# A change to a kernel

A Trainium2 kernel in Tile. Each change is traced through the code before it is run; then its result is given, and at the end why.

## The inputs

From the reference program:

~~~python
D_MODEL = 1024
BATCH = 1
SEQ = 512
DEPTH = 1
GRID_W = 64
CTX_LEN = 256
EPS = 1e-6
N_MOD = 6
MLA_V = 128
MLA_HEADS = D_MODEL // MLA_V
MLA_NOPE = 128
MLA_ROPE = 64
MLA_QK = MLA_NOPE + MLA_ROPE
MLA_Q_RANK = 3 * D_MODEL // 4
MLA_KV_RANK = D_MODEL // 4
MLA_WIDTH = MLA_HEADS * MLA_V
ROPE_BASE = 10000.0
Q_BLOCK = 128
HG_DK = 128
HG_HEADS = D_MODEL // HG_DK
HG_DV = D_MODEL // HG_HEADS
HG_FDIM = HG_HEADS * HG_DK
HG_WIDTH = HG_HEADS * HG_DV
HG_CHUNK = 64
N_EXPERTS = 32
TOP_K = 4
D_EXPERT = D_MODEL
SWIGLU_LIMIT = 7.0
SWIGLU_ALPHA = 1.702
MOE_BLOCK = 128
IN_SPLITS = (MLA_Q_RANK, MLA_KV_RANK + MLA_ROPE, HG_FDIM, HG_FDIM, HG_FDIM, HG_WIDTH, HG_WIDTH, D_MODEL, D_MODEL)
D_IN = MLA_Q_RANK + MLA_KV_RANK + MLA_ROPE + 3 * HG_FDIM + 2 * HG_WIDTH + 2 * D_MODEL
kernel_name = 'hybrid_mla_hgrn2_moe_diffusion_block'
_drawn_inputs = setup_inputs
def setup_inputs(seed: int = 0) -> dict:
    key = jax.random.key(seed)
    ks = jax.random.split(key, 24)
    f32 = jnp.float32
    nrm = lambda k, shape, scale: jax.random.normal(k, shape, f32) * scale
    gain = lambda k, shape: 1.0 + 0.02 * jax.random.normal(k, shape, f32)
    return {
        'x': nrm(ks[0], (BATCH, SEQ, D_MODEL), 1.0),
        'c': nrm(ks[1], (BATCH, D_MODEL), 1.0),
        'ctx': nrm(ks[2], (BATCH, CTX_LEN, D_MODEL), 1.0),
        'c_ctx': nrm(ks[3], (D_MODEL,), 1.0),
        'w_mod': nrm(ks[4], (DEPTH, D_MODEL, N_MOD * D_MODEL), 0.5 * D_MODEL ** -0.5),
        'b_mod': nrm(ks[5], (DEPTH, N_MOD * D_MODEL), 0.02),
        'norm_mix_g': gain(ks[6], (DEPTH, D_MODEL)),
        'w_in': nrm(ks[7], (DEPTH, D_MODEL, D_IN), D_MODEL ** -0.5),
        'mla_q_norm_g': gain(ks[8], (DEPTH, MLA_Q_RANK)),
        'w_q_b': nrm(ks[9], (DEPTH, MLA_Q_RANK, MLA_HEADS * MLA_QK), MLA_Q_RANK ** -0.5),
        'mla_kv_norm_g': gain(ks[10], (DEPTH, MLA_KV_RANK)),
        'w_kv_b': nrm(ks[11], (DEPTH, MLA_KV_RANK, MLA_HEADS * (MLA_NOPE + MLA_V)), MLA_KV_RANK ** -0.5),
        'hg_lb_logits': nrm(ks[12], (2, DEPTH + 1, HG_FDIM), 1.0),
        'hg_norm_g': gain(ks[13], (DEPTH, HG_DV)),
        'w_out': nrm(ks[14], (DEPTH, D_MODEL, D_MODEL), D_MODEL ** -0.5),
        'norm_ffn_g': gain(ks[15], (DEPTH, D_MODEL)),
        'w_router': nrm(ks[16], (DEPTH, D_MODEL, N_EXPERTS), D_MODEL ** -0.5),
        'b_router': nrm(ks[17], (DEPTH, N_EXPERTS), 0.01),
        'w_gate_up': nrm(ks[18], (DEPTH, N_EXPERTS, D_MODEL, 2 * D_EXPERT), D_MODEL ** -0.5),
        'b_gate_up': nrm(ks[19], (DEPTH, N_EXPERTS, 2 * D_EXPERT), 0.01),
        'w_down': nrm(ks[20], (DEPTH, N_EXPERTS, D_EXPERT, D_MODEL), D_EXPERT ** -0.5),
        'b_down': nrm(ks[21], (DEPTH, N_EXPERTS, D_MODEL), 0.01),
        'final_norm_g': gain(ks[22], (D_MODEL,)),
    }
def setup_inputs(seed=0):
    import zlib
    import numpy as np
    out = dict(_drawn_inputs(seed))
    spreads = {}
    factors = {'ctx': 4.152,
     'norm_mix_g': 7.195,
     'mla_q_norm_g': 8.0,
     'w_q_b': 2.748,
     'mla_kv_norm_g': 8.0,
     'hg_lb_logits': 4.328,
     'hg_norm_g': 8.0,
     'norm_ffn_g': 18.007,
     'b_router': 44.184,
     'b_gate_up': 64.0,
     'b_down': 200.0,
     'final_norm_g': 23.976}
    for name, (base, spread) in spreads.items():
        noise = np.random.default_rng([zlib.crc32(name.encode()), seed]).standard_normal(out[name].shape)
        drawn = base * np.exp(spread * noise) if base else spread * noise
        out[name] = jnp.asarray(drawn.astype(out[name].dtype))
    for name, factor in factors.items():
        out[name] = (out[name] * factor).astype(out[name].dtype)
    return out
~~~

## The kernel

This version passes the check below. Parts that the changes do not touch are left out, as marked.

~~~python
from collections import deque
from contextlib import ExitStack
import numpy as np
import concourse.bass as bass
import concourse.tile as tile
from concourse import mybir
from concourse.bass import ds
from concourse._compat import with_exitstack
F32 = mybir.dt.float32
F32R = mybir.dt.float32r
BF16 = mybir.dt.bfloat16
I32 = mybir.dt.int32
U32 = mybir.dt.uint32
U8 = mybir.dt.uint8
AF = mybir.ActivationFunctionType
OP = mybir.AluOpType
# ... lines 17 to 19 left out
D = 1024
S = 512
CT = 256
T = S + CT
NH = 8
# ... lines 25 to 32 left out
K_ID, K_PERM, K_TRI, K_IOTA = 0, 128, 256, 384
# ... lines 34 to 43 left out
def comb(t, width, b, n, off=0):
    a = t[:, 0, off:off + 1]
    ap = [list(a.ap[0])]
    if n // (2 * b) > 1:
        ap.append([2 * b, n // (2 * b)])
    ap.append([width + b, 2])
    if b > 1:
        ap.append([1, b])
    return bass.AP(tensor=a.tensor, offset=a.offset, ap=ap)
# ... lines 53 to 56 left out
def tile_block(ctx: ExitStack, tc: tile.TileContext, x, xc, cols, w_mod, b_mod, w_in, w_q_b, w_kv_b,
               w_out, g_ffn, w_r, b_r, w_gu, b_gu, w_dn, b_dn, g_fin, cst, rope, msk, out):
    nc = tc.nc
    V, A, G, PE, SP = nc.vector, nc.scalar, nc.gpsimd, nc.tensor, nc.sync
# ... lines 61 to 67 left out
    ident = cs[:, K_ID:K_ID + 128]
# ... lines 69 to 90 left out
    def rstd_small(dst, ss, n, w):
        G.tensor_scalar(dst, ss, 1.0 / n, EPS, op0=OP.mult, op1=OP.add)
        return G.tensor_tensor(dst, dst, neghalf[:, :w], OP.pow).ins
# ... lines 94 to 97 left out
    def bank():
        return aps.tile([128, S], F32, name="acc")
# ... lines 100 to 124 left out
    with tc.tile_pool(name="pa", bufs=1) as pa:
# ... lines 126 to 150 left out
        V.tensor_tensor(le, lg, lm.broadcast_to([128, 2, 2, NH]), OP.subtract)
# ... lines 152 to 159 left out
        for i in range(6):
            sq = pa.tile([128, D], BF16, name="sq")
            A.activation(sq, xts[i], AF.Square, accum_out=ss[:, i:i + 1])
            rstd_small(rs[:, i:i + 1], ss[:, i:i + 1], D, 1)
            V.tensor_scalar(xts[i], xts[i], rs[:, i:i + 1], None, op0=OP.mult)
            p = wide().rearrange("p a (k t) -> p (a k) t", t=128)
            for k in range(KD):
                PE.transpose(p[:, k], xts[i][:, k * 128:(k + 1) * 128], ident)
            dst = xnT[:, :, i * 128:(i + 1) * 128]
            if i % 2:
                A.activation(dst, p, AF.Copy)
            else:
                V.tensor_copy(dst, p)
        ac = pa.tile([128, KD, 2], F32, name="ac")
        bc = pa.tile([128, KD, 2], F32, name="bc")
        for g in range(2):
            for which in (1, 0):
                pm = bank()[:, :128]
                for k in range(KD):
                    w = wms[8 * g + 4 * (1 - which) + k // 2]
                    for j in range(4):
                        PE.matmul(pm[32 * j:32 * j + 32], sc32[:, k], w[:, k % 2, j * 128:(j + 1) * 128],
                                  start=k == 0, stop=k == KD - 1)
                mr = pa.tile([128, 128], F32, name="mr", bufs=2)
                A.activation(mr, pm, AF.Copy)
                pt = blocks()
                PE.transpose(pt[:, 0], mr, ident)
                pt = pt[:, 0].rearrange("p (j c) -> p j c", j=4)[:, :, :2]
                sl = slice(4 * g, 4 * g + 4)
                bm = col[:, C_BM + which * KD + 4 * g:C_BM + which * KD + 4 * g + 4]
                dst = (bc if which == 0 else ac)[:, sl]
                V.tensor_tensor(dst, pt, bm[:, :, None].broadcast_to([128, 4, 2]), OP.add)
                if which == 1:
                    gm = col[:, C_GM + 4 * g:C_GM + 4 * g + 4]
                    V.scalar_tensor_tensor(dst, dst, 1.0, gm[:, :, None].broadcast_to([128, 4, 2]),
                                           op0=OP.add, op1=OP.mult)
            for k in range(4 * g, 4 * g + 4):
                hf = pa.tile([128, T], F32, name="hf", bufs=2)
                for j, (a, b) in enumerate(((0, S), (S, T))):
                    V.tensor_scalar(hf[:, a:b], xnT[:, k, a:b], ac[:, k, j:j + 1], bc[:, k, j:j + 1],
                                    op0=OP.mult, op1=OP.add)
                split(hh[:, k], hl[:, k], hf)
    HT = T // 2
    def halves(ps):
        return ps[:, :, :HT]
    def by_half(a):
        return a.rearrange("p (a b) -> p a b", a=2)
    def load_split(c0, width=128):
        raw = ring()[:, :KD * width].rearrange("p (k c) -> p k c", k=KD)
        SP.dma_start(raw, w_in[:, c0:c0 + width].rearrange("(k p) c -> p k c", p=128))
        hi, lo = hi_lo()
        for r in range(128 // width):
            rs_ = slice(r * width, (r + 1) * width)
            split(hi[:, :, rs_], lo[:, :, rs_], raw)
        return hi, lo
    def three(ps, parts, wh, wl, xh, xl, first, last):
        for n, (w, x) in enumerate(((wh, xh), (wh, xl), (wl, xh))):
            for j, (a, b) in enumerate(parts):
                PE.matmul(ps[:, j, :b - a], w, x[:, a:b], start=first and n == 0, stop=last and n == 2)
    ALL, LAT = ((0, HT), (HT, T)), ((0, S),)
    kinds = ("f", "b", "v", "q", "g", "gh", "gm")
    columns = deque([(OFF[kind] + h * 128, 128) for h in range(NH) for kind in kinds])
    columns.extend([(j * 128, 128) for j in range(6)] + [(OFF_KV + j * 128, 128) for j in range(2)] + [(OFF_KR, 64)])
    ahead = deque()
    def weights():
        while columns and len(ahead) < 3:
            ahead.append(load_split(*columns.popleft()))
        return ahead.popleft()
    def project(ps, w, parts):
        hi, lo = w
        for k in range(KD):
            three(ps, parts, hi[:, k], lo[:, k], hh[:, k], hl[:, k], k == 0, k == KD - 1)
            yield 3 * sum(max(b - a, 384 // len(parts)) for a, b in parts) / 2400
    def interleave(main, fill, gap, side=iter(())):
        debt = 0
        for _ in main:
            next(side, None)
            debt += gap
            while debt > 0:
                t = next(fill, None)
                if t is None:
                    break
                debt -= t
    yA, yG = [None] * NH, [None] * NH
    with tc.tile_pool(name="hg", bufs=1) as hg:
        mk = hg.tile([128, 7, S], U8, name="mk")
        mkf = ring()
        SP.dma_start(mkf[:, :896], msk)
        for c in range(4):
            V.tensor_copy(mk[:, :, c * 128:(c + 1) * 128], mkf[:, :896].rearrange("p (l t) -> p l t", l=7))
        def mod_row(j):
            acc = ring()
            for k in range(KD):
                raw = ring()
                SP.dma_start(raw, w_mod[k * 128:(k + 1) * 128, j * D:(j + 1) * D])
                if k == 0:
                    V.tensor_scalar(acc, raw, sc_c[:, 0, 0:1], None, op0=OP.mult)
                else:
                    V.scalar_tensor_tensor(acc, raw, sc_c[:, k, 0:1], acc, op0=OP.mult, op1=OP.add)
                yield
            row = ring()[:1]
            SP.dma_start(row, b_mod[j:j + 1])
            if j == 4:
                gr = ring()[:1]
                SP.dma_start(gr, g_ffn)
            for n in range(2):
                ns = slice(n * S, (n + 1) * S)
                p = blocks().rearrange("p a b -> p (a b)")
                PE.matmul(p[:1], ones[:, 0:1], acc[:, ns], start=True, stop=True)
                V.tensor_tensor(row[:, ns], row[:, ns], p[:1], OP.add)
            if j == 4:
                V.scalar_tensor_tensor(row, row, 1.0, gr, op0=OP.add, op1=OP.mult)
            G.dma_start(mrow[j - 2:j - 1], row)
            yield
        def bias_parts():
            for j in range(6):
                raw = ring()[:96, :S]
                src, n, c0 = (b_gu, 2 * D, j * S) if j < 4 else (b_dn, D, (j - 4) * S)
                SP.dma_start(raw, bass.AP(tensor=src.tensor, offset=src.offset + c0, ap=[[0, 3], [n, NE], [1, S]]))
                b = hg.tile([96, S], BF16, name="bb")
                G.tensor_copy(b, raw)
                for rows in (64, 32):
                    G.tensor_tensor(raw[:rows], raw[:rows], b[:rows], OP.subtract)
                    G.tensor_copy(b[:rows], raw[:rows])
                G.dma_start(bias_d[:, j * S:(j + 1) * S], b)
                yield
                yield
        st = {}
        def projections(jobs):
            for h, kind in jobs:
                w = weights()
                ps = wide()
                yield from project(ps, w, ALL if kind in "fbv" else LAT)
                take(h, kind, halves(ps), ps[:, 0])
        def take(h, kind, full, lat):
            s = st.setdefault(h, {})
            if kind in ("f", "b"):
                s[kind] = hg.tile([128, T], F32, name="sg", bufs=3)
                A.activation(by_half(s[kind]), full, AF.Sigmoid)
            elif kind == "v":
                vT = hg.tile([128, T], F32, name="sg", bufs=3)
                A.activation(by_half(vT), full, AF.Copy)
                s["v"] = hg.tile([128, 6, 128], F32, name="vv", bufs=2)
                for c0, c1 in ((0, 3), (3, 6)):
                    p = blocks()
                    for c in range(c0, c1):
                        PE.transpose(p[:, c - c0], vT[:, c * 128:(c + 1) * 128], ident)
                    A.activation(s["v"][:, c0:c1], p[:, :c1 - c0], AF.Copy)
            elif kind == "q":
                t = hg.tile([128, S], F32, name="gt", bufs=2)
                A.activation(t, lat, AF.Sigmoid)
                s["q"] = hg.tile([128, S], F32, name="q", bufs=2)
                V.scalar_tensor_tensor(s["q"], lat, 128 ** -0.5, t, op0=OP.mult, op1=OP.mult)
            elif kind == "g":
                t = hg.tile([128, S], F32, name="gt", bufs=2)
                A.activation(t, lat, AF.Sigmoid)
                s["G"] = hg.tile([128, S], F32, name="gate", bufs=2) if h < NH - 1 else y2k(F32, "gate")
                V.scalar_tensor_tensor(s["G"], lat, col[:, C_HG:C_HG + 1], t, op0=OP.mult, op1=OP.mult)
            elif kind == "gh":
                t = hg.tile([128, S], F32, name="gt", bufs=2)
                A.activation(t, lat, AF.Sigmoid)
                V.tensor_tensor(s["G"], s["G"], t, OP.mult)
            else:
                yG[h] = y2k(F32, "yG")
                A.activation(yG[h], lat, AF.Sigmoid)
        def diagonal(p, a, b):
            for c in range(4):
                for j in range(4):
                    js = slice(32 * j, 32 * j + 32)
                    c0 = 128 * c + 32 * j
                    PE.matmul(p[js, c, js], a[:, c0:c0 + 32], b(c0), start=True, stop=True)
        def core(h):
            s = st[h]
            tt = hg.tile([128, 2, T], F32, name="tt1")
            for d, kind in enumerate("fb"):
                V.tensor_scalar(tt[:, d], s[kind], lbm[:, d, h:h + 1], lb[:, d, h:h + 1], op0=OP.mult, op1=OP.add)
            kk = hg.tile([128, 2, T], F32, name="kk")
            V.tensor_scalar(kk, tt, -1.0, 1.0, op0=OP.mult, op1=OP.add)
            ks = hg.tile([128, S], F32, name="kc", bufs=2)
            V.tensor_tensor(ks, kk[:, 0, :S], kk[:, 1, :S], OP.add)
            q = s["q"]
            qq = hg.tile([128, 2, S], F32, name="qq")
            V.tensor_tensor(qq[:, 0], q, tt[:, 1, :S], OP.mult)
            V.tensor_tensor(qq[:, 1], q, tt[:, 0, :S], OP.mult)
            att = hg.tile([128, 4, 128], F32, name="att")
            yield
            p = bank().rearrange("p (c t) -> p c t", c=4)
            diagonal(p, ks, lambda c0: q[:, c0:c0 + 32])
            G.memset(att, 0.0)
            for j in range(4):
                js = slice(32 * j, 32 * j + 32)
                V.tensor_tensor(att[js, :, js], p[js, :, js], ident[js, None, js].broadcast_to([32, 4, 32]), OP.mult)
            m = T
            for li in range(7):
                b = 1 << li
                kc = hg.tile([128, S], F32, name="kc", bufs=2)
                A.activation(kc, comb(kk, T, b, S), AF.Copy)
                yield
                p = bank().rearrange("p (c t) -> p c t", c=4)
                if b <= 16:
                    diagonal(p, kc, lambda c0: comb(qq, S, b, 32, c0))
                else:
                    for c in range(4):
                        PE.matmul(p[:, c], kc[:, c * 128:(c + 1) * 128], comb(qq, S, b, 128, c * 128),
                                  start=True, stop=True)
                kv_ = comb(kk, T, b, T)
                mu = comb_mul(tt, m)
                if b > 1:
                    mu = bass.AP(tensor=mu.tensor, offset=mu.offset, ap=[list(z) for z in mu.ap] + [[0, b]])
                V.tensor_tensor(kv_, kv_, mu, OP.mult)
                m //= 2
                t2 = hg.tile([128, 2, m], F32, name=f"tt{2 * b}")
                tv = tt.rearrange("p d (j e) -> p d j e", e=2)
                V.tensor_tensor(t2, tv[:, :, :, 0], tv[:, :, :, 1], OP.mult)
                nb = S // (2 * b)
                for d in range(2):
# ... lines 376 to 388 stand in the diff
            order = ((4, 5, 0, 1, 2), (4, 5, 3, 2, 1))
            kT = hg.tile([128, 10, 128], F32, name="kT")
            v = s["v"]
            sN = hg.tile([128, 2, 4, 128], F32, name="sN")
            yield
            turns = [(d, c) for d in range(2) for c in order[d]]
            for i in range(0, 10, 4):
                p = blocks()
                n = min(4, 10 - i)
                for j, (d, c) in enumerate(turns[i:i + n]):
                    PE.transpose(p[:, j], kk[:, d, c * 128:(c + 1) * 128], ident)
                A.activation(kT[:, i:i + n], p[:, :n], AF.Copy)
            yield
            for d in range(2):
                dS = blocks()
                PE.matmul(dS[:, 0], kT[:, 5 * d], v[:, 4], start=True, stop=False)
                PE.matmul(dS[:, 0], kT[:, 5 * d + 1], v[:, 5], start=False, stop=True)
                for j in range(2, 5):
                    PE.matmul(dS[:, j - 1], kT[:, 5 * d + j], v[:, order[d][j]], start=True, stop=True)
                V.tensor_copy(sN[:, d, 0], dS[:, 0])
                for j in range(3):
                    c = order[d][j + 2]
                    V.scalar_tensor_tensor(sN[:, d, j + 1], sN[:, d, j], tt[:, d, c:c + 1], dS[:, j + 1],
                                           op0=OP.mult, op1=OP.add)
            yield
            of = bank()
            o = of.rearrange("p (c t) -> p c t", c=4)
            for c in range(4):
                cs_ = slice(c * 128, (c + 1) * 128)
                PE.matmul(o[:, c], v[:, c], att[:, c], start=True, stop=False)
                PE.matmul(o[:, c], sN[:, 0, c], qq[:, 1, cs_], start=False, stop=False)
                PE.matmul(o[:, c], sN[:, 1, 3 - c], qq[:, 0, cs_], start=False, stop=True)
            sq = y2k(F32, "sq")
            A.activation(sq, of, AF.Square)
            yA[h] = y2k(F32, "yA")
            V.tensor_copy(yA[h], of)
            yield
            p = bank()
            PE.matmul(p, ones, sq, start=True, stop=True)
            s["r"] = sq
            A.activation(s["r"], p, AF.Sqrt, scale=1.0 / 128, bias=epsc)
            V.reciprocal(s["r"], s["r"])
        def finish(h):
            s = st.pop(h)
            V.tensor_tensor(yA[h], yA[h], s["r"], OP.mult)
            V.tensor_tensor(yA[h], yA[h], s["G"], OP.mult)
        jobs = [[(h, kind) for kind in kinds] for h in range(NH)]
        late = jobs[-1][4:]
        del jobs[-1][4:]
        for _ in projections(jobs[0]):
            pass
        side = iter(())
        for h in range(NH):
            fill = projections(jobs[h + 1] if h + 1 < NH else late)
            if 2 <= h <= 5:
                side = mod_row(h)
            elif h == 1:
                side = bias_parts()
            interleave(core(h), fill, GAP if h + 1 < NH else GAP / 3, side)
            for _ in fill:
                next(side, None)
            for _ in side:
                pass
            finish(h)
    with tc.tile_pool(name="ml", bufs=1) as ml:
        qh = ml.tile([128, 6, S], F32R, name="qh")
        ql = ml.tile([128, 6, S], F32R, name="ql")
        ch = ml.tile([128, 2, T], F32R, name="ch")
        cl = ml.tile([128, 2, T], F32R, name="cl")
        krh = ml.tile([128, T], F32R, name="krh")
        krs = ml.tile([128, T], F32R, name="krs")
        rp = ml.tile([128, 2, S], F32, name="rp")
        G.dma_start(rp, rope.rearrange("p (a s) -> p a s", a=2))
        def rotate(dst, src, pool, tag):
            p = bank()
            PE.matmul(p, cs[:, K_PERM:K_PERM + 128], src, start=True, stop=True)
            t = pool.tile([128, T], F32, name=tag)[:, :S]
            V.tensor_tensor(t, p, rp[:, 1], OP.mult)
            V.tensor_tensor(dst, src, rp[:, 0], OP.mult)
            V.tensor_tensor(dst, dst, t, OP.add)
        with tc.tile_pool(name="mq", bufs=1) as mq:
            def normed(dst_h, dst_l, n, parts, gcol, nm):
# ... lines 471 to 488 left out
                for a, e in parts:
                    sums = bank()[:, :e - a]
# ... lines 491 to 510 left out
        with tc.tile_pool(name="mw", bufs=1, side="right") as mw:
            prs = {}
            def queries_keys(pr):
# ... lines 514 to 543 left out
                for j in range(2):
                    own, other = slice(64 * j, 64 * j + 64), slice(64 - 64 * j, 128 - 64 * j)
# ... lines 546 to 569 left out
            def pair_values(pr):
# ... lines 571 to 574 left out
                for tp in range(3):
                    ps = aps.tile([128, 2, 2, 128], F32, name="tp")
                    for t2 in range(2):
                        ts_ = slice((2 * tp + t2) * 128, (2 * tp + t2 + 1) * 128)
# ... lines 579 to 585 left out
            def scores(h):
                r = prs[h // 2]
                j = h % 2
                hs = slice(j * 64, (j + 1) * 64)
                P[h] = []
                for qt in range(4):
                    qs = slice(qt * 128, (qt + 1) * 128)
# ... lines 593 to 609 left out
            def values(h):
                r = prs[h // 2]
                j = h % 2
                acc = bank()
                def turned(kt):
                    tp = blocks().rearrange("p a b -> p (a b)")
                    for qt in range(4):
                        PE.transpose(tp[:, qt * 128:(qt + 1) * 128], P[h][qt][:, kt * 128:(kt + 1) * 128], ident)
# ... lines 618 to 681 left out
    for i in range(3):
        rs_ = slice(32 * i, 32 * i + 32)
        G.tensor_copy(sel0[rs_], ident[rs_, 32 * i:32 * i + 2])
# ... lines 685 to 726 left out
    def expert_slots(pool, pspool, tag, e0, n):
        ps = pspool.tile([128, 512], F32, name=tag)
        m = 8 * NR
        for i in range(n):
            e = e0 + i
            pe = pool.tile([128, 4, CAP], BF16, name="pe", bufs=1)
            V.tensor_tensor(pe, iota[:, None, :CAP].broadcast_to([128, 4, CAP]),
                            rankm[:, :, e:e + 1].broadcast_to([128, 4, CAP]), OP.is_equal)
# ... lines 735 to 740 left out
            for p0, c0, b, w in parts:
                for t in range(4):
                    PE.matmul(ps[p0:p0 + 32, c0:c0 + 8 * w], pe[:, t, 32 * b:32 * b + 32],
                              info[:, t, e, None].broadcast_to([128, w, 8]), start=t == 0, stop=t == 3)
        es = slice(e0, e0 + n)
# ... lines 746 to 750 left out
    with tc.tile_pool(name="wo", bufs=2, side="right") as wo:
# ... lines 752 to 778 left out
        G.iota(info[:, :, :, 0], pattern=[[0, 4], [0, NE]], base=0, channel_multiplier=1,
               allow_small_or_imprecise_dtypes=True)
        G.iota(info[:, :, :, 1], pattern=[[1, 4], [0, NE]], base=0, channel_multiplier=0,
# ... lines 782 to 784 left out
        for i in range(3):
            rs_ = slice(32 * i, 32 * i + 32)
# ... lines 787 to 797 left out
        V.tensor_tensor(wrt, wrt, mcol[:, 1, :, None].broadcast_to([128, KD, NE]), OP.mult)
        def out_half(mix, t, n, i0=0, i1=KD):
            ts_, ns = slice(t * 128, (t + 1) * 128), slice(n * S, (n + 1) * S)
# ... lines 801 to 806 left out
        def residual(t, mix, st_, n):
            ns = slice(n * S, (n + 1) * S)
# ... lines 809 to 812 left out
        def turn(st_, n):
            x1, h2, sm, hT = st_
            p = aps.tile([128, 4, 128], F32, name="tp")
            for k in range(4):
                PE.transpose(p[:, k], x1[:, (4 * n + k) * 128:(4 * n + k + 1) * 128], ident)
            return A.activation(hT[:, 4 * n:4 * n + 4], p, AF.Copy).ins
        def second_norm(t, st_):
            ts_ = slice(t * 128, (t + 1) * 128)
            x1, h2, sm, hT = st_
            G.tensor_tensor(sm[:, 0:1], sm[:, 0:1], sm[:, 1:2], OP.add)
            rstd_small(sm[:, 2:3], sm[:, 0:1], D, 1)
            V.scalar_tensor_tensor(h2, x1, sm[:, 2:3], mrows[:, 2], op0=OP.mult, op1=OP.mult)
            (V if t == 3 else G).tensor_tensor(h2, h2, mrows[:, 1], OP.add)
# ... lines 826 to 832 left out
        def route(t, st_, pl):
# ... lines 834 to 843 left out
            b4 = lambda a: a[:, None, :].broadcast_to([128, NE, 4])
            V.tensor_tensor(oh, iota[:, :NE, None].broadcast_to([128, NE, 4]), b4(ixf), OP.is_equal)
# ... lines 846 to 937 left out
    for xg in xgs:
        G.memset(xg, 0.0)
# ... lines 940 to 946 left out
    with tc.tile_pool(name="mo", bufs=2) as mo, tc.tile_pool(name="eps", bufs=2, space=PSUM) as eps:
# ... lines 948 to 952 left out
        def sort_experts():
# ... lines 954 to 961 left out
            row = lambda a: a[:, None, :].broadcast_to([128, NE, NE])
            lane = lambda a: a[:, :, None].broadcast_to([128, NE, NE])
# ... lines 964 to 971 left out
            few = lambda a: a[:, None, :].broadcast_to([128, 16, NE])
            ixf = ixa.rearrange("p t c -> p (t c)")
            V.tensor_tensor(o4, few(num), ixf[:, :, None].broadcast_to([128, 16, NE]), OP.is_equal)
            V.tensor_tensor(o4, o4, few(place), OP.mult)
            V.tensor_reduce(out=ixf, in_=o4, axis=AX.X, op=OP.add)
            V.tensor_tensor(ohp, num[:, None, :, None].broadcast_to([128, 4, NE, 4]),
                            ixa[:, :, None, :].broadcast_to([128, 4, NE, 4]), OP.is_equal)
# ... lines 979 to 985 left out
        def places_of_tokens():
# ... lines 987 to 994 left out
            V.tensor_tensor(ohp, ohp, p4a[:, :, None, :].broadcast_to([128, 4, NE, 4]), OP.mult)
# ... lines 996 to 1000 left out
        def overflow_blocks():
# ... lines 1002 to 1012 left out
            bc = lambda a: a[:, None, :].broadcast_to([128, NOV, NE])
            orr = mo.tile([128, 4, NOV], F32, name="ovr", bufs=1)
            total = lambda i: V.tensor_reduce(out=orr[:, i], in_=le[1], axis=AX.X, op=OP.add)
            V.tensor_tensor(le[0], bc(ov[:, 2]), iota[:, :NOV, None].broadcast_to([128, NOV, NE]), OP.is_le)
# ... lines 1017 to 1020 left out
            V.tensor_tensor(le[0], bc(iota[:, :NE]), orr[:, 0, :, None].broadcast_to([128, NOV, NE]), OP.is_equal)
# ... lines 1022 to 1030 left out
        def gather(xg, idx):
            G.indirect_dma_start(out=xg, out_offset=None, in_=h2d,
                                 in_offset=bass.IndirectOffsetOnAxis(ap=idx, axis=0),
                                 bounds_check=S - 1, oob_is_err=False)
        def add_rows(x1, y, idx):
            G.indirect_dma_start(out=x1, out_offset=bass.IndirectOffsetOnAxis(ap=idx, axis=0), in_=y,
# ... lines 1037 to 1039 left out
        def turned(xg, n):
            r = []
            for a in range(2):
                p = eps.tile([128, 4, 128], F32, name="tp")[:, :, :n]
                for k in range(4):
                    PE.transpose(p[:, k], xg[:n, (4 * a + k) * 128:(4 * a + k + 1) * 128], ident[:n, :n])
# ... lines 1046 to 1055 left out
        def places(e, r, w, c0=0):
# ... lines 1057 to 1060 left out
            for i, (b, c) in enumerate(parts):
                yield slice(32 * i, 32 * i + 32), slice(32 * b, 32 * b + 32), slice(c0 + c * w, c0 + (c + 1) * w)
# ... lines 1063 to 1066 left out
        def bias(ps, e, w, c0):
            one = (sel0 if e < 2 else sel)[:, e:e + 1].to_broadcast([96, 32])
            for r in rounds(e):
                for rows, slots, cols_ in places(e, r, w, c0):
# ... lines 1071 to 1092 left out
        def turned_acts(e, g):
            aT = [y2k(F32, "aT")[:, :4 * CAPS[e]].rearrange("p (k s) -> p k s", s=CAPS[e]) for _ in range(2)]
            for r0, n in ((0, 2), (2, 1))[:len(rounds(e)) - 1]:
                p = eps.tile([128, 4, 128], F32, name="tp")[:, :2 * n]
                for i in range(2 * n):
                    r, j = r0 + i // 2, i % 2
                    PE.transpose(p[:, i], g[:, 256 * r + j:256 * (r + 1):2], ident)
# ... lines 1100 to 1133 left out
        G.dma_start(m5, bass.AP(tensor=mrow.tensor, offset=mrow.offset + 3 * D, ap=[[0, 128], [1, D]]))
        m5a, m5b = y2k(F32, "m5"), y2k(F32, "m5")
        m5x = [m5a[:, :256], m5a[:, 256:], m5b[:, :256]]
        for r in range(NR):
            G.tensor_copy(m5x[r][:96], m5[:96, 256 * r:256 * r + 256])
            G.tensor_copy(m5x[r][96:], m5[96:, 768:])
        m5c = y2k(F32, "m5")
        m5y = [m5c[:, :256], m5c[:, 256:]]
        for r in range(2):
            G.tensor_copy(m5y[r][:64], m5[:64, 256 * r:256 * r + 256])
            G.tensor_copy(m5y[r][64:], m5[64:, S + 256 * r:S + 256 * r + 256])
# ... lines 1145 to 1169 left out
        def weighed(y, ps, pb):
            for n in range(2):
                ns = slice(n * S, (n + 1) * S)
                V.scalar_tensor_tensor(y[:, ns], ps[:, n], pb, m5[:y.shape[0], ns], op0=OP.mult, op1=OP.mult)
        def load_x2():
            for t in range(4):
                xs.append(buffer(hold[1 + t])[:, :D])
                for a, b, x1 in x1p:
                    G.dma_start(xs[t][:, a:b], x1[t * 128:(t + 1) * 128])
# ... lines 1179 to 1189 left out
        V.tensor_tensor(oh, iota[:, None, :].broadcast_to([128, 4, 128]), gf.broadcast_to([128, 4, 128]), OP.is_equal)
# ... lines 1191 to 1203 left out
        with tc.For_i(0, n_any):
            with tc.For_i(0, n_ov) as i:
# ... lines 1206 to 1208 left out
                V.tensor_tensor(rk, rankm[:, :, ds(ev, 1)], ov_r[:, None, ds(i, 1)].broadcast_to([128, 4, 1]), OP.subtract)
                pe = mo.tile([128, 4, 128], BF16, name="pe", bufs=1)
                V.tensor_tensor(pe, iota[:, None, :].broadcast_to([128, 4, 128]), rk.broadcast_to([128, 4, 128]),
# ... lines 1212 to 1224 left out
                def in_turn(src):
                    h = y2k(F32, "oT")
                    p = eps.tile([128, 4, 128], F32, name="tp").rearrange("p a b -> p (a b)")
                    for k in range(4):
                        PE.transpose(p[:, k * 128:(k + 1) * 128], src[:, k * 128:(k + 1) * 128], ident)
                    V.tensor_copy(h, p)
                    return h.rearrange("p (k s) -> p k s", s=128)
                def layer(ps, part, xT, w):
                    for n in range(2):
                        c0 = part * D + n * S
                        PE.matmul(ps[:, n], selc, bias_t[:, c0:c0 + S], start=True, stop=False)
# ... lines 1236 to 1259 left out
def _consts():
# ... lines 1261 to 1275 left out
    for li in range(7):
        b = 1 << li
        same = (p[:, None] // (2 * b) == p[None, :] // (2 * b)) & (p[:, None] // b != p[None, :] // b)
        msk[:, li] = same
# ... lines 1280 to 1311 left out
~~~

## The check

Each version is built for the chip and then run in the instruction-level simulator with its race detector on. The run must end, and the outputs must be finite and agree with the reference within bounds. A version can fail by a data race, a semaphore race, a deadlock, NaN or inf, wrong values, a read of memory that it has not written, or a refusal by the build. The simulator fills memory that was never written with NaN and refuses most reads of bytes that still belong to an earlier tile. Tile gives a tile its slot at its first write; tiles of one tag take their slots in the order in which the code first writes them, while other ready work may be reordered; a deadlock over slots is found when the kernel is built. The race detector takes semaphore waits and drains, with what follows from them, as order. Queue order serves between TensorE's matmuls and transposes, except in the row-tile case below; on another engine it does not order a compute instruction's write after an earlier compute instruction's read, whatever the distance. It also counts as data races, when nothing orders them, two engines on one PSUM bank and 32-partition quadrant, reads included; two matmuls from different row tiles of one tiling mode into one bank and quadrant; and two Pool instructions in which different Q7 cores both read or both write the same 16 partitions, the cores being counted from each operand's start partition. A wait on an engine's compute instruction covers its earlier compute instructions. Most reads of SBUF or PSUM bytes last written under another tensor's name are refused, padding included.

## Change 1, to the kernel above

~~~diff
--- before.py
+++ after.py
@@ -376,13 +376,7 @@
                     qv = qq[:, d].rearrange("p (j e i) -> p j e i", e=2, i=b)[:, :, d]
                     fv = tt[:, 1 - d, :S // b].rearrange("p (j e) -> p j e", e=2)[:, :, 1 - d:2 - d]
                     V.tensor_tensor(qv, qv, fv.broadcast_to([128, nb, b]), OP.mult)
-                mask = mk[:, li].rearrange("p (c t) -> p c t", c=4)
-                if b <= 16:
-                    for j in range(4):
-                        js = slice(32 * j, 32 * j + 32)
-                        V.copy_predicated(att[js, :, js], mask[js, :, js], p[js, :, js])
-                else:
-                    V.copy_predicated(att, mask, p)
+                V.copy_predicated(att, mk[:, li].rearrange("p (c t) -> p c t", c=4), p)
                 tt = t2
             V.tensor_scalar(kk[:, 0, S:S + 128], kk[:, 0, S:S + 128], tt[:, 0, 5:6], None, op0=OP.mult)
             V.tensor_scalar(kk[:, 1, S + 128:], kk[:, 1, S + 128:], tt[:, 1, 4:5], None, op0=OP.mult)
~~~

### Trace

1. The diff has one hunk, inside the `for li in range(7)` loop of `core(h)`. It removes the name `mask`, the `if b <= 16` branch with its four `V.copy_predicated(att[js, :, js], mask[js, :, js], p[js, :, js])`, and the `else`. It adds one `V.copy_predicated(att, mk[:, li]..., p)` for every `li`. The buffers touched are `att` [128,4,128] F32 in SBUF, `mk` U8 in SBUF, and `p`, one PSUM bank of the tag `acc`. No tag, semaphore or allocation changes.

2. Shapes of the new operands. `att` is [128,4,128]; `mk[:, li]` is [128,512], rearranged to [128,4,128]; `p` is `bank()` of [128,512] F32, rearranged to [128,4,128]. The three agree. The same call with the same three views was the removed `else` arm, used at b = 32 and 64. VectorE takes one PSUM input here, `p`, and the Trainium skill's PSUM page allows at most one tensor input from PSUM. Legality closes.

3. Who writes `mk` and `att` in full? `mk` is filled by four copies over `c*128:(c+1)*128`, all seven levels and all 128 partitions. `att` gets `G.memset(att, 0.0)` over the whole tile, then four diagonal products before the loop. Every byte of both has a writer under its own name before the new read or write.

4. Is the mask zero where the old code did not copy? `_consts` sets `same = (p // (2b) == t // (2b)) & (p // b != t // b)`. For b = 16 the groups are 32 wide, so ones lie only inside 32x32 diagonal blocks; for b = 1 they lie in 2x2 blocks. The packing into `msk` is partly left out, but with this construction the cells outside the diagonal blocks carry 0. By value, `att` would be unchanged there.

5. Who writes `p`? Each trip does `p = bank().rearrange(...)`, a fresh `acc` tile. At li = 0, b = 1, the branch `if b <= 16` above still calls `diagonal(p, kc, ...)`. Its loop writes `p[js, c, js]`: for c = 0, j = 0, partitions 0-31, columns 0-31; for j = 1, partitions 32-63, columns 32-63; j = 3 gives partitions 96-127, columns 96-127. The last trip, c = 3, j = 3, writes flat columns 480-511 of partitions 96-127.

6. Count for li = 0: 16 matmuls of 32x32 cells give 16384 written cells of the 128x512 = 65536. On partitions 0-31, for example, columns 32-127, 160-255, 288-383 and 416-511 get no write under this tile. The same holds for li = 1, 2, 3 and 4 (b = 2, 4, 8, 16). At li = 5 and 6, `PE.matmul(p[:, c], ...)` with 128 columns fills the whole bank for c = 0..3.

7. Does `start=True` write the rest? The PSUM page states that such a matmul clears only the has_written bits of the bank and quadrants, and leaves data it does not name in place. So those cells keep what an earlier `acc` tile left, or nothing at all.

8. Does the mask keep the new instruction from reading them? The source operand is the whole access pattern `p`, 512 elements on each of 128 partitions; the predicate decides which results reach `att`, while the operand names all cells. The check states that most reads of bytes last written under another tensor's name are refused, and earlier `bank()` tiles such as `pm = bank()[:, :128]` and the preceding `p` used this tag. The read at li = 0, h = 0 thus covers 49152 cells this tile never wrote. The old four slices named exactly the written blocks.

9. Ordering of the new call. The reader is one VectorE instruction after the 16 TensorE writes to the same tile, and Tile derives that wait from the tile's accesses. The `bank()` writer that next takes this tile's slot waits for the release of this tile, whose accessors include the new read. The AluOp chain on `kk`, `qq` and `tt` is untouched. No race appears.

10. Could NaN come first? Unselected cells do not pass to `att`, so stale or NaN content would not reach an output by value. The refusal of the read comes at the first trip, before any output.

11. Weighing: values, shapes and order hold; the certain fault on every schedule is the wide read of `p` at levels b = 1 to 16, met at li = 0 of head 0. The forecast is a refused read of unwritten or older-tile bytes.

Verdict before the run: it reads memory that it has not written, or goes out of bounds (chance of passing: 5 in 100).

### Result

The version read memory that it had not written, or went out of bounds.

~~~text
RuntimeError: Attempt to read data for psum tensor acc_886 (id: 26) accessed memory that's potentially conflicting with
  - acc_396 (line 99, id: 13)
~~~

## Trying a fix

Step 8 found this, with the count in step 6: the wide read names cells that `diagonal` leaves unwritten. The message's acc_886 (id 26) is that `p`; acc_396 (line 99, id 13) is an older `bank()` tile whose bytes remain. With the single whole-tile copy kept, every level must fill `p`.

~~~diff
--- before.py
+++ after.py
@@ -357,10 +357,7 @@
                 yield
                 p = bank().rearrange("p (c t) -> p c t", c=4)
-                if b <= 16:
-                    diagonal(p, kc, lambda c0: comb(qq, S, b, 32, c0))
-                else:
-                    for c in range(4):
-                        PE.matmul(p[:, c], kc[:, c * 128:(c + 1) * 128], comb(qq, S, b, 128, c * 128),
-                                  start=True, stop=True)
+                for c in range(4):
+                    PE.matmul(p[:, c], kc[:, c * 128:(c + 1) * 128], comb(qq, S, b, 128, c * 128),
+                              start=True, stop=True)
                 kv_ = comb(kk, T, b, T)
                 mu = comb_mul(tt, m)
~~~

Four 128x128 products now write all 65536 cells of `p` at all seven levels, so the single predicated copy reads only this tile. Diagonal cells take the same operands as before; the mask drops the added cells. No tile or space is added. The small risk is `comb` with b from 1 to 16 at n = 128, but it gives at most three free dimensions, as at b = 32. Chance of passing: 93 in 100.

The patched version passed the check.

The run confirms that filling `p` removes the refused read and that `comb` works at 128 columns for small `b`; no chip ran it. It cures the fault and keeps the single copy. With the removed slices, which name only written blocks, the levels at `b <= 16` need not fill `p`. Given up are the narrow products at `b <= 16`: 49152 extra cells per level, which the mask drops. The `diagonal(p, ks, ...)` tile is still read in written slices and needs no mending.

## Why change 1 failed

The deciding rule is the check's: most reads of bytes last written under another tensor's name are refused, and a predicate does not narrow what the operand reads. Before the change, the slices `p[js, :, js]` named only the blocks that `diagonal` had written.

Only the checker objects. `_consts` puts mask ones inside the 32-wide groups for `b <= 16`, so stale cells are not selected, and the PSUM page says unnamed bytes keep old data. This was not run on a chip.

The trace in hindsight. The forecast was right, by the right cause. Steps 5, 6 and 8 decided it, and they hold.

The result settles the question put in step 8, whether a predicated source counts as read in full. The message names neither trip nor head, so "li = 0, h = 0" remains likely. Step 4 rightly called the packing of `msk` partly left out; its conclusion on zeros fits what is printed, and the pass of the patched version agrees with it, since the mask there drops freshly computed cells at `b <= 16`. The patched version keeps the order that step 9 traced.

To carry over. When several sliced predicated copies are merged into one whole-tile copy, count which source cells the producing matmuls wrote, since a zero mask does not shrink the read.
